# A change to a kernel

A Trainium2 kernel in Tile. Each change is traced through the code before it is run; then its result is given, and at the end why.

## The inputs

From the reference program:

~~~python
D_MODEL = 1024
BATCH = 1
SEQ = 256
DEPTH = 4
N_MIXERS = 3
N_RET = (DEPTH + 2) // 3
N_MOBA = (DEPTH + 1) // 3
N_DIFF = DEPTH // 3
RET_HEADS = 4
RET_DK = D_MODEL // RET_HEADS
RET_DV = 2 * RET_DK
RET_CHUNK = 128
ROPE_BASE = 10000.0
ATTN_HEADS = 16
HEAD_DIM = D_MODEL // ATTN_HEADS
MOBA_BLOCK = 256
MOBA_TOPK = 3
MOBA_Q_CHUNK = 16
DIFF_HEADS = ATTN_HEADS // 2
DIFF_V_DIM = 2 * HEAD_DIM
ATTN_Q_BLOCK = 128
REL_BUCKETS = 32
REL_MAX_EXACT = REL_BUCKETS // 2
REL_MAX_DISTANCE = 1024
D_FF = 4 * D_MODEL
EPS = 1e-6
NEG = -1e30
kernel_name = "hybrid_retention_moba_diffattn_trunk"
_drawn_inputs = setup_inputs
def setup_inputs(seed: int = 0) -> dict:
    key = jax.random.key(seed)
    ks = jax.random.split(key, 18)
    def nrm(k, shape, scale):
        return jax.random.normal(k, shape, jnp.float32) * scale
    D = D_MODEL
    ret_in = 2 * RET_HEADS * RET_DK + 2 * RET_HEADS * RET_DV
    return {
        "x": nrm(ks[0], (BATCH, SEQ, D), 1.0),
        "rel_bias": nrm(ks[1], (REL_BUCKETS, ATTN_HEADS), 0.5),
        "norm1": 1.0 + nrm(ks[2], (DEPTH, D), 0.02),
        "norm2": 1.0 + nrm(ks[3], (DEPTH, D), 0.02),
        "w_up": nrm(ks[4], (DEPTH, D, D_FF), D ** -0.5),
        "w_down": nrm(ks[5], (DEPTH, D_FF, D), D_FF ** -0.5),
        "ret_w_in": nrm(ks[6], (N_RET, D, ret_in), D ** -0.5),
        "ret_w_out": nrm(ks[7], (N_RET, RET_HEADS * RET_DV, D), (RET_HEADS * RET_DV) ** -0.5),
        "moba_w_in": nrm(ks[8], (N_MOBA, D, 3 * ATTN_HEADS * HEAD_DIM), D ** -0.5),
        "moba_q_norm": 1.0 + nrm(ks[9], (N_MOBA, HEAD_DIM), 0.02),
        "moba_k_norm": 1.0 + nrm(ks[10], (N_MOBA, HEAD_DIM), 0.02),
        "moba_w_out": nrm(ks[11], (N_MOBA, ATTN_HEADS * HEAD_DIM, D), (ATTN_HEADS * HEAD_DIM) ** -0.5),
        "diff_w_in": nrm(ks[12], (N_DIFF, D, 3 * ATTN_HEADS * HEAD_DIM), D ** -0.5),
        "diff_q_norm": 1.0 + nrm(ks[13], (N_DIFF, HEAD_DIM), 0.02),
        "diff_k_norm": 1.0 + nrm(ks[14], (N_DIFF, HEAD_DIM), 0.02),
        "diff_lambda": nrm(ks[15], (N_DIFF, 4, HEAD_DIM), 0.1),
        "diff_subln": 1.0 + nrm(ks[16], (N_DIFF, DIFF_V_DIM), 0.02),
        "diff_w_out": nrm(ks[17], (N_DIFF, DIFF_HEADS * DIFF_V_DIM, D), (DIFF_HEADS * DIFF_V_DIM) ** -0.5),
    }
def setup_inputs(seed=0):
    import zlib
    import numpy as np
    out = dict(_drawn_inputs(seed))
    spreads = {}
    factors = {'moba_q_norm': 8.0,
     'moba_k_norm': 8.0,
     'diff_q_norm': 8.0,
     'diff_k_norm': 8.0,
     'diff_subln': 8.0}
    for name, (base, spread) in spreads.items():
        noise = np.random.default_rng([zlib.crc32(name.encode()), seed]).standard_normal(out[name].shape)
        drawn = base * np.exp(spread * noise) if base else spread * noise
        out[name] = __import__('jax').numpy.asarray(drawn.astype(out[name].dtype))
    for name, factor in factors.items():
        out[name] = (out[name] * factor).astype(out[name].dtype)
    return out
~~~

## The kernel

This version passes the check below. Parts that the changes do not touch are left out, as marked.

~~~python
import math
from contextlib import ExitStack
import numpy as np
import concourse.bass as bass
import concourse.tile as tile
from concourse import mybir
from concourse._compat import with_exitstack
F32 = mybir.dt.float32
F32R = mybir.dt.float32r
I32 = mybir.dt.int32
AF = mybir.ActivationFunctionType
OP = mybir.AluOpType
AX = mybir.AxisListType
P = 128
S = 256
D = 1024
DEPTH = 4
DFF = 4096
KC = D // P
RH, RDK, RDV = 4, 256, 512
AH, HD = 16, 64
NB_REL = 32
EPS = 1e-6
# ... lines 24 to 41 stand in the diff
    pa = ctx.enter_context(tc.tile_pool(name="pa", bufs=4, space=PSUM))
# ... lines 43 to 55 stand in the diff
    def run_due():
        while True:
            due = [p for p in pending if p[0] <= clock[0]]
            if not due:
                return
            p = min(due, key=lambda p: p[:3])
            pending.remove(p)
            p[3](*p[4])
    def tick():
        clock[0] += 1
        run_due()
    def hi_lo(i, a, b, narrow):
        n = a * b
        hi = wp.tile([P, n], F32R, tag="hi", name="whi", bufs=NPC)
        odd = i % 2
# ... lines 71 to 76 stand in the diff
    def spec_a(w, base, pitch, c0):
        specs.append((ap2(w, base + c0, [[pitch, P], [P * pitch, 8], [1, 256]]), 8, 256))
    def spec_b(w, base, pitch, c0):
        for kh in range(2):
            specs.append((ap2(w, base + kh * 512 * pitch + c0,
                              [[pitch, P], [P * pitch, 4], [1, 512]]), 4, 512))
    def spec_o(w, base, r0):
        specs.append((ap2(w, base + r0 * D, [[D, P], [P * D, 2], [1, D]]), 2, D))
    def spec_mlp(l):
        def up(s):
            spec_a(w_up, l * D * DFF, DFF, s * 256)
        def down(s):
            spec_o(w_down, l * DFF * D, s * 256)
        up(0)
        for s in range(16):
            if s + 1 < 16:
                up(s + 1)
            down(s)
    for l in range(DEPTH):
# ... lines 96 to 114 left out
    def load_raw(part=0, of=1):
# ... lines 116 to 118 left out
        src, a, b = specs[i]
        if part == 0:
            raws[i] = rp.tile([P, a, b], F32, tag="raw", name="raw", bufs=NRAW)
        hs = slice(part * (a // of), (part + 1) * (a // of))
        nc.sync.dma_start(raws[i][:, hs, :], src[:, hs, :])
        if part == of - 1:
            nxt[0] += 1
    def parts(i, n):
        m = n if i > 3 else n // 2
        return [slice(c, c + m) for c in range(0, n, m)]
    def split_piece():
        i = nxt[1]
        r = i // 2
        if r >= len(specs):
            return
# ... lines 134 to 140 stand in the diff
    def split_lo():
        i = nxt[3]
        if i not in pieces:
            return
        nxt[3] += 1
        hi, lo, half = pieces[i]
        for part in parts(i, half.shape[1]):
            DVE.tensor_tensor(lo[:, part], half[:, part], hi[:, part].bitcast(F32), op=OP.subtract)
        pieces[i] = (hi, lo)
# ... lines 150 to 155 left out
                split_piece()
            if nxt[3] <= nxt[2] + al:
                split_lo()
            if (a, b) == (nxt[1], nxt[3]):
                return
    def take():
        p = pieces.pop(nxt[2])
# ... lines 163 to 187 stand in the diff
    load_raw(1, 2)
# ... lines 189 to 217 stand in the diff
    def wn(l, which, k):
# ... lines 219 to 225 stand in the diff
        for _ in range(3):
            eng.tensor_tensor(t, y, y, op=OP.mult)
            if eng is DVE:
                eng.scalar_tensor_tensor(t, t, -0.5, v, op0=OP.mult, op1=OP.mult)
                eng.scalar_tensor_tensor(y, t, 1.5, y, op0=OP.add, op1=OP.mult)
            else:
                eng.tensor_tensor(t, t, v, op=OP.mult)
                eng.tensor_scalar(t, t, -0.5, 1.5, op0=OP.mult, op1=OP.add)
                eng.tensor_tensor(y, t, y, op=OP.mult)
    st = {}
    def norm_new(mlp_in=False):
        n = KC * S
        lo = xp.tile([P, n + 48], F32R, tag="xlo", name="xlo")
        hi = xp.tile([P, n + 80], F32R, tag="xhi", name="xhi")
# ... lines 240 to 273 stand in the diff
        PE.matmul(ps, lhsT=al, rhs=bh, start=False, stop=last, skip_group_check=True)
    def mm_a(ps, half, first_of_phase=False):
        if not first_of_phase:
            advance()
        hi, lo = take()
        for m in range(2):
            for kk in range(4):
                k = half * 4 + kk
                passes(ps[:, m * S:(m + 1) * S], hi[:, kk, m * P:(m + 1) * P], lo[:, kk, m * P:(m + 1) * P],
                       st["hi"][:, k, :], st["lo"][:, k, :],
                       half == 0 and m == 0 and kk == 0, half == 1 and m == 1 and kk == 3)
                if first_of_phase and m == 0 and kk == 2:
                    tick()
        tick()
    def first_qk(ps):
# ... lines 289 to 307 stand in the diff
            ACT.activation(hi[:, kk], raw, AF.Copy)
            DVE.tensor_tensor(lo[:, kk], raw, hi[:, kk].bitcast(F32), op=OP.subtract)
        def meet(pr):
            ks = (2 * pr, 2 * pr + 1)
            hi, lo = pieces[pr // 2]
            for k in ks:
                for m in range(2):
                    mc = slice(m * P, (m + 1) * P)
                    pc = ps[:, m * S:(m + 1) * S]
                    PE.matmul(pc, lhsT=hi[:, k % 4, mc], rhs=st["hi"][:, k, :], start=k == 0 and m == 0, stop=False,
                              skip_group_check=True)
                    PE.matmul(pc, lhsT=hi[:, k % 4, mc], rhs=st["lo"][:, k, :], start=False, stop=False,
                              skip_group_check=True)
            for k in ks:
                for m in range(2):
                    mc = slice(m * P, (m + 1) * P)
                    PE.matmul(ps[:, m * S:(m + 1) * S], lhsT=lo[:, k % 4, mc], rhs=st["hi"][:, k, :], start=False,
                              stop=k == KC - 1 and m == 1, skip_group_check=True)
        turn(0)
# ... lines 327 to 332 stand in the diff
                nxt[1] = nxt[2] = nxt[3] = 2
                load_raw()
                for _ in range(2):
                    split_piece()
                    split_lo()
            if pr:
                tick()
        for i in range(2):
            pieces.pop(i)
    def mm_b(pst, q, first_of_phase=False):
        if not first_of_phase:
            advance()
        hi, lo = take()
        for kk in range(2):
            k = q * 2 + kk
            for t in range(2):
                tt = slice(t * P, (t + 1) * P)
                passes(pst[t], st["hi"][:, k, tt], st["lo"][:, k, tt], hi[:, kk, :], lo[:, kk, :],
# ... lines 351 to 402 stand in the diff
            U[s] = [(uh[:, m, :], ul[:, m, :]) for m in range(2)]
        def up(s):
            ps = aux_bank("up")
            mm_a(ps, 0, s == 0)
            mm_a(ps, 1)
            act_u(s, ps)
        up(0)
        acc = False
        for s in range(16):
            if s + 1 < 16:
                up(s + 1)
            if not acc:
                acc_new()
                acc = True
            if s < 14:
                for m in range(2):
                    out_piece(U[s][m], s == 0 and m == 0)
                del U[s]
# ... lines 421 to 429 stand in the diff
            kd = mp.tile([P, 8, S], F32, tag="kd", name="kd")
            ACT.dma_start(kd[:, 0:6, :], rd)
        cos_b = kd[:, 0:1, :].to_broadcast([P, 2, S])
        sin_b = kd[:, 1:2, :].to_broadcast([P, 2, S])
        def rotary(ps, dst):
            v = ps.rearrange("p (m s) -> p m s", m=2)
            a = mp.tile([P, 2, S], F32, tag="t2k", name="ra", bufs=4)
            b = mp.tile([P, 2, S], F32, tag="t2k", name="rb_", bufs=4)
            DVE.tensor_tensor(a, v, cos_b, op=OP.mult)
            DVE.tensor_tensor(b, v, sin_b, op=OP.mult)
            DVE.tensor_tensor(dst[:, 0, :], a[:, 0, :], b[:, 1, :], op=OP.subtract)
            DVE.tensor_tensor(dst[:, 1, :], b[:, 0, :], a[:, 1, :], op=OP.add)
        def scores(h, e):
            ps = aux_bank("s")
            qk = e["qk"]
            for jt, (o, n) in enumerate(((0, S), (P, P))):
                c0 = jt * S
                for c in range(2):
                    PE.matmul(ps[:, c0:c0 + n], lhsT=qk[:, 2 + c, jt * P:(jt + 1) * P],
                              rhs=qk[:, c, o:S], start=c == 0, stop=c == 1)
            s = mp.tile([P, GL], F32, tag="pe", name="s", bufs=9)
            for jt, n in ((0, S), (1, P)):
                c0 = jt * S
                DVE.scalar_tensor_tensor(s[:, c0:c0 + n], ps[:, c0:c0 + n], st["r2"][:, jt:jt + 1],
                                         kd[:, 2 + h, :n], op0=OP.mult, op1=OP.mult)
            s2 = mp.tile([P, 2, GL], F32R, tag="pe", name="s2", bufs=9)
            ACT.activation(s2[:, 0, :], s, AF.Copy)
            DVE.tensor_tensor(s2[:, 1, :], s, s2[:, 0, :].bitcast(F32), op=OP.subtract)
            e["s"] = s2
        def av(h, e):
            s, (vh, vl) = e["s"], e["v"]
            o = [aux_bank("o") for _ in range(2)]
            for i, (c0, kt, first, last) in enumerate(((0, 0, True, True), (P, 0, True, False), (S, 1, False, True))):
                cc = slice(c0, c0 + P)
                passes(o[min(i, 1)], s[:, 0, cc], s[:, 1, cc], vh[:, kt, :], vl[:, kt, :], first, last)
            so = small("so", [P, 2])
            for t in range(2):
                ACT.activation(junk[:, :512], o[t], AF.Square, accum_out=so[:, t:t + 1])
            m = small("om", [P, 2])
            POOL.tensor_tensor(m, so, st["r2"], op=OP.mult)
            POOL.tensor_scalar(m, m, 1.0 / RDV, EPS, op0=OP.mult, op1=OP.add)
            f = small("of", [P, 2])
            rsqrt(f, m, "of", POOL)
# ... lines 473 to 479 stand in the diff
                DVE.scalar_tensor_tensor(g[:, t, :], pst[t], r, g[:, t, :], op0=OP.mult, op1=OP.mult)
            e["g"] = g
        def gated(h, e, t):
            go = mp.tile([P, 512], F32, tag="t2k", name="go", bufs=4)
            DVE.scalar_tensor_tensor(go, e["o"][t], e["f"][:, t:t + 1], e["g"][:, t, :],
# ... lines 485 to 493 stand in the diff
            v = ps.rearrange("p (i s) -> p i s", i=4)
            hi = OT[h][0][:, :, t * P:(t + 1) * P]
            lo = OT[h][1][:, :, t * P:(t + 1) * P]
            ACT.activation(hi, v, AF.Copy)
# ... lines 498 to 504 stand in the diff
                if l == 0 and h == 0 and w == 0:
                    first_qk(ps)
                else:
                    mm_a(ps, 0, h == 0 and w == 0)
                    mm_a(ps, 1)
                rotary(ps, qk[:, 2 * w:2 * w + 2, :])
            later(2, scores, h, e)
            for w in range(2):
                pst = [mm_bank("vg") for _ in range(2)]
                for q in range(4):
# ... lines 515 to 522 stand in the diff
                        DVE.tensor_tensor(vl[:, t, :], pst[t], vh[:, t, :].bitcast(F32), op=OP.subtract)
                    e["v"] = vh, vl
                    later(1, av, h, e)
                else:
                    gate(h, e, pst)
                    for t in range(2):
                        gated(h, e, t)
                        later(2, to_feat, h, e, t)
        acc_new()
# ... lines 532 to 538 stand in the diff
        bk = mp.tile([NB_REL, GL], F32, tag="pe", name="bk", bufs=9)
        POOL.dma_start(bk, c_bucket)
        msk = mp.tile([AH, GL], F32, tag="pe", name="msk", bufs=9)
        POOL.dma_start(msk, bass.AP(tensor=c_mask.tensor, offset=c_mask.offset, ap=[[0, AH], [1, GL]]))
        ps = aux_bank("gps")
        PE.matmul(ps[:AH, :GL], lhsT=rb, rhs=bk, start=True, stop=True)
        gs = mp.tile([AH, GL], F32, tag="pe", name="gs", bufs=9)
        DVE.tensor_tensor(gs, ps[:AH, :GL], msk, op=OP.add)
        POOL.dma_start(g, gs)
        for b in range(4):
            BT[b] = op_.tile([P, 4, S], F32, tag="ot%d" % b if b < 2 else "ol%d" % (b - 2), name="bt")
            POOL.dma_start(BT[b], bass.AP(tensor=g.tensor, offset=g.offset + b * 4 * GL,
                                          ap=[[1, P], [GL, 4], [1, S]]))
    def lambda_full():
        lam = mp.tile([P, 4, HD], F32, tag="pe", name="lam", bufs=9)
        POOL.dma_start(lam, bass.AP(tensor=diff_lambda.tensor, offset=diff_lambda.offset,
                                    ap=[[0, P], [HD, 4], [1, HD]]))
        d = small("ld", [P, 2])
        for i in range(2):
            DVE.scalar_tensor_tensor(junk[:, :HD], lam[:, 2 * i, :], 1.0, lam[:, 2 * i + 1, :],
                                     op0=OP.mult, op1=OP.mult, accum_out=d[:, i:i + 1])
        ACT.activation(d, d, AF.Exp)
        nl = const.tile([P, 1], F32, name="nl")
        DVE.tensor_tensor(nl, d[:, 1:2], d[:, 0:1], op=OP.subtract)
        DVE.tensor_scalar(nl, nl, -lam_init, None, op0=OP.add)
        st["nl"] = nl
    def attention(l):
# ... lines 566 to 578 stand in the diff
            lambda_full()
# ... lines 580 to 586 stand in the diff
            em = small("qem", [P, 2])
            POOL.tensor_scalar(em, st["me"], EPS, None, op0=OP.mult)
            for t in range(2):
                sq = mp.tile([P, 512], F32, tag="t2k", name="sq", bufs=4)
                ACT.activation(sq, pst[t], AF.Square)
                DVE.tensor_reduce(ss[:, t, :], sq.rearrange("p (h d) -> p h d", d=HD), axis=AX.X, op=OP.add)
            for t in range(2):
                DVE.tensor_scalar(m[:, t, :], ss[:, t, :], 1.0 / HD, em[:, t:t + 1], op0=OP.mult, op1=OP.add)
            f = small("qf", [P, 2, 8])
            if not isk:
                rsqrt(f, m, "qf", POOL)
            later(0 if isk else 2, qk_scale, b, isk, pst, m, f)
        def qk_scale(b, isk, pst, m, f):
            if isk:
                rsqrt(f, m, "qf", DVE)
            qn = []
            for t in range(2):
                o = mp.tile([P, 512], F32, tag="t2k", name="qn", bufs=4)
                DVE.tensor_tensor(o.rearrange("p (h d) -> p h d", d=HD),
                                  pst[t].rearrange("p (h d) -> p h d", d=HD),
                                  f[:, t, :].unsqueeze(2).to_broadcast([P, 8, HD]), op=OP.mult)
                qn.append(o)
            later(3 if isk else 2, qk_t, b, isk, qn)
        def qk_t(b, isk, qn):
            for t in range(2):
                ps = aux_bank("qkT")
                for i in range(4):
                    PE.transpose(ps[:, i * P:(i + 1) * P], qn[t][:, i * P:(i + 1) * P], ident)
                v = ps.rearrange("p (i s) -> p i s", i=4)
                tt = slice(t * P, (t + 1) * P)
# ... lines 617 to 629 stand in the diff
                for hh in range(2):
                    hd = slice(hh * HD, (hh + 1) * HD)
                    PE.matmul(banks[hh][:, qt * P:qt * P + n], lhsT=QT[b][hd, i, qt * P:(qt + 1) * P],
                              rhs=KT[b][hd, i, :n], start=True, stop=True, skip_group_check=True)
            for qt in range(2):
                n = (qt + 1) * P
                e = E[qt]
                for hh in range(2):
                    h = 2 * p + hh
# ... lines 639 to 646 stand in the diff
            rs = small("rs", [P, 2, 2])
            DVE.reciprocal(rs, sm)
            if diff:
                c = small("dc", [P, 2])
                DVE.scalar_tensor_tensor(c, sm[:, :, 0], st["nl"], rs[:, :, 1], op0=OP.mult, op1=OP.mult)
                for qt in range(2):
                    DVE.scalar_tensor_tensor(E[qt][:, 0, :], E[qt][:, 1, :], c[:, qt:qt + 1], E[qt][:, 0, :],
                                             op0=OP.mult, op1=OP.add)
            else:
                for qt in range(2):
                    for hh in range(2):
                        DVE.tensor_scalar(E[qt][:, hh, :], E[qt][:, hh, :], rs[:, qt, hh:hh + 1], None, op0=OP.mult)
            later(2, probs_t, p, E)
        def probs_t(p, E):
            PT[p] = []
            pp = mp.tile([P, 2, GL], F32, tag="pe", name="pT", bufs=9)
            for hh in range(1 if diff else 2):
                ps = aux_bank("pT")
# ... lines 665 to 677 left out
        def av_moba(p):
            ps = aux_bank("oT")
            for kt in range(2):
                for hh in range(2):
                    c0 = (2 * p + hh) * HD
                    PE.matmul(ps[hh * HD:(hh + 1) * HD, kt * P:S], lhsT=V[kt][:, c0:c0 + HD],
                              rhs=PT[p][hh][:, kt * S:kt * P + S], start=kt == 0, stop=kt == 1,
                              skip_group_check=True)
            b, i = divmod(p, 4)
            hi, lo = OT[b][0][:, i, :], OT[b][1][:, i, :]
            ACT.activation(hi, ps[:, :S], AF.Copy)
            DVE.tensor_tensor(lo, ps[:, :S], hi.bitcast(F32), op=OP.subtract)
        def av_diff(b):
# ... lines 691 to 693 left out
            for i in range(4):
# ... lines 695 to 699 left out
                vs = slice(p * P, (p + 1) * P)
                PE.matmul(ps[:, 0], lhsT=s[:, 0:P], rhs=V[0][:, vs], start=True, stop=True)
                PE.matmul(ps[:, 1], lhsT=s[:, P:S], rhs=V[0][:, vs], start=True, stop=False)
                PE.matmul(ps[:, 1], lhsT=s[:, S:GL], rhs=V[1][:, vs], start=False, stop=True)
                if i % 2 == 1:
                    for j in (i - 1, i):
                        for qt in range(2):
                            ACT.activation(junk[:, :P], banks[-1][:, j % 2, qt], AF.Square,
                                           accum_out=so[:, j, qt:qt + 1])
                POOL.tensor_copy(sums[:, i, :], SM[p][:, :, 0])
            m = small("om", [P, 4, 2])
            POOL.tensor_tensor(m, sums, sums, op=OP.mult)
            POOL.tensor_scalar(m, m, EPS, None, op0=OP.mult)
            POOL.tensor_scalar(so, so, 1.0 / P, None, op0=OP.mult)
            POOL.tensor_tensor(m, m, so, op=OP.add)
            f = small("of", [P, 4, 2])
            rsqrt(f, m, "of", POOL)
# ... lines 717 to 723 stand in the diff
        def od_t(p, on):
            ps = aux_bank("oT")
            for qt in range(2):
                PE.transpose(ps[:, qt * P:(qt + 1) * P], on[:, qt, :], ident)
            b, i = divmod(p, 4)
            hi, lo = OT[b][0][:, i, :], OT[b][1][:, i, :]
            ACT.activation(hi, ps[:, :S], AF.Copy, scale=qsc[:, 2:3])
            DVE.scalar_tensor_tensor(lo, ps[:, :S], qsc[:, 2:3], hi.bitcast(F32), op0=OP.mult, op1=OP.subtract)
        for idx, (kind, b) in enumerate(((0, 0), (1, 0), (0, 1), (1, 1), (2, 0), (2, 1))):
            pst = [mm_bank("qkv") for _ in range(2)]
# ... lines 734 to 737 left out
            if kind < 2:
                later(1, qk_norm, b, kind, pst)
            else:
                for t in range(2):
                    ACT.activation(V[t][:, b * 512:(b + 1) * 512], pst[t], AF.Copy, scale=st["r"][:, t:t + 1])
            tick()
        acc_new()
# ... lines 745 to 751 stand in the diff
    later(14, head_weights)
    for l in range(DEPTH):
        if l % 3 == 0:
            retention(l)
        else:
# ... lines 757 to 765 stand in the diff
    inv = f(10000.0) ** (-np.arange(0, RDK, 2, dtype=f) / f(RDK))
    ang = (np.arange(S, dtype=f)[None, :] * inv[:, None]).astype(f)
    rot = np.stack([np.cos(ang), np.sin(ang)]).astype(f)
    rel = np.arange(S)[None, :] - np.arange(P)[:, None]
    lg = np.log(f(1.0) - f(2.0) ** (f(-5.0) - np.arange(RH, dtype=f))).astype(np.float64)
    decay = np.where(rel[None] >= 0, np.exp(np.maximum(rel, 0)[None] * lg[:, None, None]), 0.0) * RDK ** -0.5
    dist = np.arange(GL) - 127
    n = np.maximum(dist, 0)
    nf = np.maximum(n, 1).astype(f)
    large = 16 + (np.log(nf / f(16)) / f(math.log(64.0)) * f(16)).astype(np.int32)
    bkt = np.where(n < 16, n, np.minimum(large, NB_REL - 1))
    onehot = ((np.arange(NB_REL)[:, None] == bkt[None]) & (dist >= 0)[None]).astype(f)
    mask = np.where(dist >= 0, 0.0, NEG).astype(f)[None]
    return {"c_ident": ident, "c_rd": np.concatenate([rot, decay.astype(f)]), "c_bucket": onehot, "c_mask": mask}
def kernel(**inputs):
    import concourse.bacc as _bacc
# ... lines 782 to 794 stand in the diff
~~~

## The check

Each version is built for the chip and then run in the instruction-level simulator with its race detector on. The run must end, and the outputs must be finite and agree with the reference within bounds. A version can fail by a data race, a semaphore race, a deadlock, NaN or inf, wrong values, a read of memory that it has not written, or a refusal by the build. The simulator fills memory that was never written with NaN and refuses most reads of bytes that still belong to an earlier tile. Tile gives a tile its slot at its first write; tiles of one tag take their slots in the order in which the code first writes them, while other ready work may be reordered; a deadlock over slots is found when the kernel is built.

## Change 1, to the kernel above

~~~diff
--- before.py
+++ after.py
@@ -24,18 +24,17 @@
 NEG = -1e30
 GL = 384
 @with_exitstack
-def trunk(ctx, tc, x_in, rel_bias, norm1, norm2, w_up, w_down, ret_w_in, ret_w_out,
-          moba_w_in, moba_q_norm, moba_k_norm, moba_w_out,
-          diff_w_in, diff_q_norm, diff_k_norm, diff_lambda, diff_subln, diff_w_out,
+def trunk(ctx, tc, x_t, cols, rel_bias, w_up, w_down, ret_w_in, ret_w_out, moba_w_in, moba_w_out,
+          diff_w_in, diff_lambda, diff_w_out,
           c_ident, c_rd, c_bucket, c_mask, out):
     nc = tc.nc
     PE, ACT, DVE, POOL = nc.tensor, nc.scalar, nc.vector, nc.gpsimd
     PSUM = bass.MemoryType.PSUM
     const = ctx.enter_context(tc.tile_pool(name="const", bufs=1))
+    xp = ctx.enter_context(tc.tile_pool(name="xp", bufs=1))
+    wp = ctx.enter_context(tc.tile_pool(name="wp", bufs=1))
+    up_ = ctx.enter_context(tc.tile_pool(name="up", bufs=1))
     op_ = ctx.enter_context(tc.tile_pool(name="op", bufs=1))
-    xp = ctx.enter_context(tc.tile_pool(name="xp", bufs=1))
-    up_ = ctx.enter_context(tc.tile_pool(name="up", bufs=1))
-    wp = ctx.enter_context(tc.tile_pool(name="wp", bufs=1))
     mp = ctx.enter_context(tc.tile_pool(name="mp", bufs=1))
     rp = ctx.enter_context(tc.tile_pool(name="rp", bufs=1))
     pm = ctx.enter_context(tc.tile_pool(name="pm", bufs=4, space=PSUM))
@@ -43,13 +42,14 @@
     dram = ctx.enter_context(tc.tile_pool(name="dram", bufs=1, space=bass.MemoryType.DRAM))
     ctx.enter_context(tc.manual_schedule())
     NRAW, NPC = 3, 6
+    GAP_UP, GAP_MP = 112, 8
     def mm_bank(name):
         return pm.tile([P, 512], F32, tag="mm", name=name)
     def aux_bank(name):
         return pa.tile([P, 512], F32, tag="aux", name=name)
     pending = []
     clock = [0, 0]
-    ORDER = {"av_moba": 0, "av_diff": 0, "probs_t": 1, "softmax": 2, "qk_t": 4, "qk_norm": 5}
+    ORDER = {"av_moba": 0, "av_diff": 0, "probs_t": 1, "softmax": 2, "logits": 2.5, "qk_t": 4, "qk_norm": 5}
     def later(n, fn, *a):
         clock[1] += 1
         pending.append((clock[0] + n, ORDER.get(fn.__name__, 3), clock[1], fn, a))
@@ -71,6 +71,10 @@
         lo = wp.tile([P, n + (32 if odd else 96)], F32R, tag="lo%d" % (i % NPC), name="wlo", bufs=1)
         o = 0 if odd == narrow else (32 if odd else 96)
         return (t.rearrange("p (a b) -> p a b", a=a) for t in (hi, lo[:, o:o + n]))
+    def p4k(name, dt=F32):
+        return up_.tile([P, 1152], dt, tag="p4k", name=name, bufs=6)
+    def p4k_at(name, a, dt=F32):
+        return p4k(name, dt)[:, 16:1040].rearrange("p (a b) -> p a b", a=a)
     specs = []
     def ap2(w, off, dims):
         return bass.AP(tensor=w.tensor, offset=w.offset + off, ap=dims)
@@ -134,7 +138,7 @@
         nxt[1] += 1
         _, a, b = specs[r]
         half = raws[r][:, (i % 2) * (a // 2):(i % 2 + 1) * (a // 2), :]
-        hi, lo = hi_lo(i, a // 2, b, a == 8)
+        hi, lo = hi_lo(i, a // 2, b, a != 4)
         for part in parts(i, a // 2):
             ACT.activation(hi[:, part], half[:, part], AF.Copy)
         pieces[i] = (hi, lo, half)
@@ -163,25 +167,30 @@
         nxt[2] += 1
         return p
     ident = const.tile([P, P], F32, name="ident")
-    rows = mp.tile([32, P], F32, tag="t2k", name="rows", bufs=4)
-    X = const.tile([P, 2, D], F32, name="X")
-    xf = x_in.rearrange("b s d -> (b s) d")
+    X = const.tile([P, KC, S], F32, name="X")
+    xv = x_t.rearrange("(k p) s -> p k s", p=P)
+    W = const.tile([P, 96], F32, name="W")
+    r2b = const.tile([P, S], F32, name="r2b")
+    ones = const.tile([P, P], F32, name="ones")
+    for t, n in ((up_, GAP_UP), (op_, 0), (mp, GAP_MP)):
+        if n:
+            fill = t.tile([P, n], F32, name="fill")
+            nc.vector.memset(fill[:, 0:1], 0.0)
     warm = const.tile([P, 1], F32, name="warm")
-    junk = const.tile([P, D], mybir.dt.bfloat16, name="junk")
+    junk = const.tile([P, 512], mybir.dt.bfloat16, name="junk")
     kd0 = mp.tile([P, 8, S], F32, tag="kd", name="kd")
     rd = c_rd.rearrange("a p s -> p a s")
     pad8 = mp.tile([P, 8], F32, name="pad8")
     nc.vector.memset(pad8, 0.0)
     DVE.memset(junk, 0.0)
     DVE.memset(warm, 0.0)
-    xv = xf.rearrange("(t p) d -> p t d", p=P)
-    ACT.dma_start(rows, norm1.rearrange("l (c p) -> (l c) p", p=P))
-    nc.sync.dma_start(X[:, :, 0:S], xv[:, :, 0:S])
-    ACT.dma_start(ident, c_ident)
+    DVE.memset(ones, 1.0)
+    ACT.dma_start(W, cols)
+    nc.sync.dma_start(X[:, 0:2, :], xv[:, 0:2, :])
     load_raw(0, 4)
     ACT.activation(warm, warm, AF.Copy)
     for i in range(1, 4):
-        nc.sync.dma_start(X[:, :, i * S:(i + 1) * S], xv[:, :, i * S:(i + 1) * S])
+        nc.sync.dma_start(X[:, 2 * i:2 * i + 2, :], xv[:, 2 * i:2 * i + 2, :])
         load_raw(i, 4)
     load_raw(0, 2)
     nc.sync.dma_start(kd0[:, 0:2, :], rd[:, 0:2, :])
@@ -189,29 +198,16 @@
     for i in range(2):
         load_raw(i, 2)
     nc.sync.dma_start(kd0[:, 2:6, :], rd[:, 2:6, :])
+    ACT.dma_start(ident, c_ident)
     hot = aux_bank("hot")
     for _ in range(9):
         PE.matmul(hot, lhsT=junk[:, :P], rhs=junk[:, :512], start=True, stop=True)
     rb = const.tile([NB_REL, AH], F32, name="rb")
-    rows2 = mp.tile([64, P], F32, tag="t2k", name="rows2", bufs=4)
     def small_loads():
         POOL.dma_start(rb, rel_bias)
-        POOL.memset(rows2, 0.0)
-        POOL.dma_start(rows2[0:32, :], norm2.rearrange("l (c p) -> (l c) p", p=P))
-        for i, w in enumerate((moba_q_norm, moba_k_norm, diff_q_norm, diff_k_norm)):
-            for g in range(2):
-                POOL.dma_start(rows2[32 + i:33 + i, g * HD:(g + 1) * HD], w)
-        POOL.dma_start(rows2[36:37, :], diff_subln)
-    W = const.tile([P, 96], F32, name="W")
-    wps = aux_bank("wps")
-    PE.transpose(wps[:, :32], rows, ident[:32, :32])
-    DVE.tensor_copy(W[:, :32], wps[:, :32])
     qsc = const.tile([P, 4], F32, name="qsc")
     lam_init = 0.8 - 0.6 * math.exp(-0.3 * 2)
     def head_weights():
-        wps2 = aux_bank("wps2")
-        PE.transpose(wps2[:, :64], rows2, ident[:64, :64])
-        DVE.tensor_copy(W[:, 32:96], wps2[:, :64])
         DVE.tensor_scalar(qsc[:, 0:1], W[:, 64:65], HD ** -0.5, None, op0=OP.mult)
         DVE.tensor_scalar(qsc[:, 1:2], W[:, 66:67], HD ** -0.5, None, op0=OP.mult)
         DVE.tensor_scalar(qsc[:, 2:3], W[:, 68:69], 1.0 - lam_init, None, op0=OP.mult)
@@ -219,7 +215,7 @@
         c = 32 * which + l * KC + k
         return W[:, c:c + 1]
     def small(name, shape):
-        return mp.tile(shape, F32, tag="sm_" + name, name=name, bufs=3)
+        return mp.tile(shape, F32, tag="sm_" + name, name=name, bufs=4 if name == "nm" else 3)
     def rsqrt(y, v, name, eng):
         t = small(name + "_t", list(v.shape))
         eng.tensor_scalar(y.bitcast(I32), v.bitcast(I32), -0.5, 1597463007.0, op0=OP.mult, op1=OP.add)
@@ -240,34 +236,41 @@
         oh, ol = (64, 48) if mlp_in else (80, 0)
         st["hi"] = hi[:, oh:oh + n].rearrange("p (k s) -> p k s", k=KC)
         st["lo"] = lo[:, ol:ol + n].rearrange("p (k s) -> p k s", k=KC)
-    def norm_quarter(l, which, c, t):
-        tt = slice(t * P, (t + 1) * P)
-        for pair in range(2):
-            ps = aux_bank("xt")
-            for i in range(2):
-                k = c * 4 + pair * 2 + i
-                PE.transpose(ps[:, i * P:(i + 1) * P], X[:, t, k * P:(k + 1) * P], ident)
-            for i in range(2):
-                k = c * 4 + pair * 2 + i
-                ACT.activation(st["hi"][:, k, tt], ps[:, i * P:(i + 1) * P], AF.Copy, scale=wn(l, which, k))
-            for i in range(2):
-                k = c * 4 + pair * 2 + i
-                DVE.scalar_tensor_tensor(st["lo"][:, k, tt], ps[:, i * P:(i + 1) * P], wn(l, which, k),
-                                         st["hi"][:, k, tt].bitcast(F32), op0=OP.mult, op1=OP.subtract)
+    def norm_part(l, which, q):
+        for k in (2 * q, 2 * q + 1):
+            ACT.activation(st["hi"][:, k, :], X[:, k, :], AF.Copy, scale=wn(l, which, k))
+        for k in (2 * q, 2 * q + 1):
+            DVE.scalar_tensor_tensor(st["lo"][:, k, :], X[:, k, :], wn(l, which, k),
+                                     st["hi"][:, k, :].bitcast(F32), op0=OP.mult, op1=OP.subtract)
+    def squares(q):
+        sq = mp.tile([P, 512], F32, tag="sq4" if q else "ssum", name="sq", bufs=3 if q else 1)
+        ACT.activation(sq, X[:, 2 * q:2 * q + 2, :].rearrange("p k s -> p (k s)"), AF.Square)
+        st["sq", q] = sq
     def rms(which):
-        ss = small("ss", [P, 2])
+        ss = st["sq", 0]
+        for q in range(1, 4):
+            DVE.tensor_tensor(ss, ss, st["sq", q], op=OP.add)
+        DVE.tensor_tensor(ss[:, :S], ss[:, :S], ss[:, S:], op=OP.add)
+        later(1, rms_sum, which, ss)
+    def rms_sum(which, ss):
+        ps = aux_bank("ms")
+        if which == 1:
+            PE.matmul(ps[:, :S], lhsT=ones, rhs=ss[:, :S], start=True, stop=True)
+            DVE.tensor_scalar(r2b, ps[:, :S], 1.0 / D, EPS, op0=OP.mult, op1=OP.add)
+            DVE.reciprocal(r2b, r2b)
+            return
         for t in range(2):
-            ACT.activation(junk, X[:, t, :], AF.Square, accum_out=ss[:, t:t + 1])
+            PE.matmul(ps[:, t:t + 1], lhsT=ss[:, t * P:(t + 1) * P], rhs=ones[:, 0:1], start=True, stop=True,
+                      skip_group_check=True)
         me = small("me", [P, 2])
-        POOL.tensor_scalar(me, ss, 1.0 / D, EPS, op0=OP.mult, op1=OP.add)
+        DVE.tensor_scalar(me, ps[:, 0:2], 1.0 / D, EPS, op0=OP.mult, op1=OP.add)
         st["me"] = me
         r2 = small("r2", [P, 2])
         DVE.reciprocal(r2, me)
         st["r2"] = r2
-        if which == 0:
-            r = small("r", [P, 2])
-            rsqrt(r, me, "r", POOL)
-            st["r"] = r
+        r = small("r", [P, 2])
+        rsqrt(r, me, "r", POOL)
+        st["r"] = r
     def passes(ps, ah, al, bh, bl, first, last):
         PE.matmul(ps, lhsT=ah, rhs=bh, start=first, stop=False, skip_group_check=True)
         PE.matmul(ps, lhsT=ah, rhs=bl, start=False, stop=False, skip_group_check=True)
@@ -289,19 +292,7 @@
         for i in range(2):
             pieces[i] = tuple(hi_lo(i, 4, S, True))
         def turn(pr):
-            bank = aux_bank("xt")
-            for i in range(2):
-                for t in range(2):
-                    c0 = i * S + t * P
-                    k = 2 * pr + i
-                    PE.transpose(bank[:, c0:c0 + P], X[:, t, k * P:(k + 1) * P], ident)
-            for i in range(2):
-                k = 2 * pr + i
-                ACT.activation(st["hi"][:, k, :], bank[:, i * S:(i + 1) * S], AF.Copy, scale=wn(0, 0, k))
-            for i in range(2):
-                k = 2 * pr + i
-                DVE.scalar_tensor_tensor(st["lo"][:, k, :], bank[:, i * S:(i + 1) * S], wn(0, 0, k),
-                                         st["hi"][:, k, :].bitcast(F32), op0=OP.mult, op1=OP.subtract)
+            norm_part(0, 0, pr)
             hi, lo = pieces[pr // 2]
             kk = slice(pr % 2 * 2, pr % 2 * 2 + 2)
             raw = raws[0][:, 2 * pr:2 * pr + 2, :]
@@ -327,6 +318,9 @@
         turn(1)
         for pr in range(4):
             meet(pr)
+            if pr == 3:
+                for q in range(4):
+                    squares(q)
             if pr < 2:
                 turn(pr + 2)
             if pr == 2:
@@ -351,52 +345,53 @@
                        q == 0 and kk == 0, q == 3 and kk == 1)
             if first_of_phase and kk == 0:
                 tick()
-    QUARTERS = ((0, 0), (0, 1), (1, 0), (1, 1))
     def acc_new():
-        st["acc"] = {q: mm_bank("acc") for q in QUARTERS}
-    def mm_o(q, piece, src, first, last):
-        c, t = q
+        st["acc"] = [mm_bank("acc") for _ in range(4)]
+    def mm_o(c, piece, src, first, last):
         hi, lo = piece
         uh, ul = src
-        tt = slice(t * P, (t + 1) * P)
-        cc = slice(c * 512, (c + 1) * 512)
-        passes(st["acc"][q], uh[:, tt], ul[:, tt], hi[:, 0, cc], lo[:, 0, cc], first, last)
+        cc = slice(c * P, (c + 1) * P)
+        half = slice(c % 2 * S, (c % 2 + 1) * S)
+        passes(st["acc"][c // 2][:, half], hi[:, 0, cc], lo[:, 0, cc], uh, ul, first and c % 2 == 0, last and c % 2 == 1)
     def out_piece(src, first):
         advance()
         pc = take()
-        for q in QUARTERS:
-            mm_o(q, pc, src, first, False)
+        for c in range(KC):
+            mm_o(c, pc, src, first, False)
         tick()
-    def finish(srcs, r2, nxt_norm):
+    def finish(srcs, mlp_out, nxt_norm):
         advance(4, 4)
         pcs = [take() for _ in srcs]
         if nxt_norm is not None:
             norm_new(nxt_norm[1] == 1)
-        for q in QUARTERS:
+        for q in range(4):
             for i, (pc, src) in enumerate(zip(pcs, srcs)):
-                mm_o(q, pc, src, False, i == len(srcs) - 1)
-            c, t = q
-            xs = X[:, t, c * 512:(c + 1) * 512]
-            ps = st["acc"][q]
-            if r2 is None:
+                for c in (2 * q, 2 * q + 1):
+                    mm_o(c, pc, src, False, i == len(srcs) - 1)
+            xs = X[:, 2 * q:2 * q + 2, :]
+            ps = st["acc"][q].rearrange("p (k s) -> p k s", k=2)
+            if mlp_out:
+                sc = mp.tile([P, 2, S], F32, tag="t2k", name="sc", bufs=4)
+                DVE.tensor_tensor(sc, ps, r2b.unsqueeze(1).to_broadcast([P, 2, S]), op=OP.mult)
+                DVE.tensor_tensor(xs, xs, sc, op=OP.add)
+            else:
                 DVE.tensor_tensor(xs, ps, xs, op=OP.add)
+            if nxt_norm is None:
+                nc.sync.dma_start(out.rearrange("(k p) s -> p k s", p=P)[:, 2 * q:2 * q + 2, :], xs)
             else:
-                DVE.scalar_tensor_tensor(xs, ps, r2[:, t:t + 1], xs, op0=OP.mult, op1=OP.add)
-            if nxt_norm is None:
-                nc.sync.dma_start(out.rearrange("b s d -> (b s) d")[t * P:(t + 1) * P, c * 512:(c + 1) * 512], xs)
-            else:
-                later(2, norm_quarter, nxt_norm[0], nxt_norm[1], c, t)
+                norm_part(nxt_norm[0], nxt_norm[1], q)
+                squares(q)
             tick()
         if nxt_norm is not None:
-            later(3, rms, nxt_norm[1])
+            later(1, rms, nxt_norm[1])
     def mlp(l):
         U = {}
         def act_u(s, ps):
             u = mp.tile([P, 512], F32, tag="t2k", name="u", bufs=4)
             ACT.activation(u, ps, AF.Relu)
             DVE.scalar_tensor_tensor(u, ps, 0.0, u, op0=OP.max, op1=OP.mult)
-            uu = up_.tile([P, 4, S], F32R, tag="p4k", name="uu", bufs=6)
-            uh, ul = uu[:, 0:2, :], uu[:, 2:4, :]
+            uu = p4k("uu", F32R)
+            uh, ul = (uu[:, o:o + 512].rearrange("p (m s) -> p m s", m=2) for o in (0, 576))
             uf = u.rearrange("p (m s) -> p m s", m=2)
             ACT.activation(uh, uf, AF.Copy)
             DVE.tensor_tensor(ul, uf, uh.bitcast(F32), op=OP.subtract)
@@ -421,9 +416,13 @@
             elif s == 14:
                 out_piece(U[s][0], False)
             else:
-                finish([U[14][1]] + U[15], st["r2"], (l + 1, 0) if l + 1 < DEPTH else None)
+                finish([U[14][1]] + U[15], True, (l + 1, 0) if l + 1 < DEPTH else None)
     def retention(l):
-        OT = {}
+        OH = [op_.tile([P, 4, S], F32R, tag="ot%d" % h, name="oh") for h in range(RH)]
+        if l == 0:
+            fill = op_.tile([P, 64], F32, name="fill")
+            nc.vector.memset(fill[:, 0:1], 0.0)
+        OT = list(zip(OH, [op_.tile([P, 4, S], F32R, tag="ol%d" % h, name="ol") for h in range(RH)]))
         if l == 0:
             kd = kd0
         else:
@@ -473,7 +472,7 @@
             POOL.tensor_tensor(f, f, st["r"], op=OP.mult)
             e["o"], e["f"] = o, f
         def gate(h, e, pst):
-            g = up_.tile([P, 2, 512], F32, tag="p4k", name="g", bufs=6)
+            g = p4k_at("g", 2)
             for t in range(2):
                 r = st["r"][:, t:t + 1]
                 ACT.activation(g[:, t, :], pst[t], AF.Sigmoid, scale=r)
@@ -485,9 +484,6 @@
                                      op0=OP.mult, op1=OP.mult)
             e["go", t] = go
         def to_feat(h, e, t):
-            if h not in OT:
-                OT[h] = (op_.tile([P, 4, S], F32R, tag="ot%d" % h, name="oh"),
-                         op_.tile([P, 4, S], F32R, tag="ol%d" % h, name="ol"))
             ps = aux_bank("oT")
             for i in range(4):
                 PE.transpose(ps[:, i * P:(i + 1) * P], e["go", t][:, i * P:(i + 1) * P], ident)
@@ -498,7 +494,7 @@
             DVE.tensor_tensor(lo, v, hi.bitcast(F32), op=OP.subtract)
         for h in range(RH):
             e = {}
-            qk = up_.tile([P, 4, S], F32, tag="p4k", name="qk", bufs=6)
+            qk = p4k_at("qk", 4)
             e["qk"] = qk
             for w in range(2):
                 ps = aux_bank("qk")
@@ -515,8 +511,8 @@
                     mm_b(pst, q)
                     tick()
                 if w == 0:
-                    vh = up_.tile([P, 2, 512], F32R, tag="p4k", name="vh", bufs=6)
-                    vl = up_.tile([P, 2, 512], F32R, tag="p4k", name="vl", bufs=6)
+                    vh = p4k_at("vh", 2, F32R)
+                    vl = p4k_at("vl", 2, F32R)
                     for t in range(2):
                         ACT.activation(vh[:, t, :], pst[t], AF.Copy)
                     for t in range(2):
@@ -532,7 +528,7 @@
         for c in range(13):
             h, i = divmod(c, 4)
             out_piece((OT[h][0][:, i, :], OT[h][1][:, i, :]), c == 0)
-        finish([(OT[3][0][:, i, :], OT[3][1][:, i, :]) for i in (1, 2, 3)], None, (l, 1))
+        finish([(OT[3][0][:, i, :], OT[3][1][:, i, :]) for i in (1, 2, 3)], False, (l, 1))
     BT = {}
     def build_bias():
         g = dram.tile([AH, GL], F32, name="gd")
@@ -566,13 +562,13 @@
         diff = l % 3 == 2
         if not BT:
             build_bias()
-        QT = [up_.tile([P, 4, S], F32, tag="p4k", name="qT", bufs=6) for _ in range(2)]
+        QT = [p4k_at("qT", 4) for _ in range(2)]
         kt2 = mp.tile([P, 2, 4, S], F32, tag="kd", name="kT")
         KT = [kt2[:, b] for b in range(2)]
         t0 = clock[0]
         def at(tk, fn, *a):
             later(max(t0 + 1 + tk - clock[0], 0), fn, *a)
-        V = [up_.tile([P, D], F32, tag="p4k", name="vt", bufs=6) for _ in range(2)]
+        V = [p4k("vt")[:, 16:1040] for _ in range(2)]
         OT = [(op_.tile([P, 4, S], F32R, tag="ot%d" % (2 + b), name="oh"),
                op_.tile([P, 4, S], F32R, tag="ol%d" % (2 + b), name="ol")) for b in range(2)]
         if diff:
@@ -580,7 +576,7 @@
         qs = qsc[:, 1:2] if diff else qsc[:, 0:1]
         ks = W[:, 67:68] if diff else W[:, 65:66]
         PT, SM = {}, {}
-        SM0, AV0 = ((12, 13, 14, 15), (19, 19, 20, 21)), (20, 24)
+        LG, EX, AV0 = ((12, 13, 14, 15), (19, 19, 20, 21)), ((12, 13, 14, 15), (20, 20, 21, 21)), (20, 24)
         def qk_norm(b, isk, pst):
             ss = small("qss", [P, 2, 8])
             m = small("qm", [P, 2, 8])
@@ -617,13 +613,12 @@
                 ACT.activation((KT if isk else QT)[b][:, :, tt], v, AF.Copy, scale=ks if isk else qs)
             if isk:
                 for i in range(4):
-                    at(SM0[b][i], softmax, b, i)
-        def softmax(b, i):
-            p = b * 4 + i
+                    at(LG[b][i], logits, b, i)
+        def logits(b, i):
             nm = small("nm", [P, 2, 2])
-            sm = mp.tile([P, 2, 2], F32, tag="smx", name="sm", bufs=12)
             ee = mp.tile([P, 2 * GL], F32, tag="pe", name="e", bufs=9)
             E = [ee[:, 0:S].rearrange("p (h k) -> p h k", h=2), ee[:, S:].rearrange("p (h k) -> p h k", h=2)]
+            p = b * 4 + i
             banks = [aux_bank("sc") for _ in range(2)]
             for qt in range(2):
                 n = (qt + 1) * P
@@ -639,8 +634,13 @@
                     DVE.tensor_tensor_reduce(e[:, hh, :], banks[hh][:, qt * P:qt * P + n],
                                              BT[h // 4][:, h % 4, n - 1::-1],
                                              -1.0, 3e38, OP.add, OP.min, accum_out=nm[:, qt, hh:hh + 1])
-                    ACT.activation(e[:, hh, :], e[:, hh, :], AF.Exp, bias=nm[:, qt, hh:hh + 1], scale=-1.0,
-                                   accum_out=sm[:, qt, hh:hh + 1])
+            at(EX[b][i], softmax, p, E, nm)
+        def softmax(p, E, nm):
+            sm = mp.tile([P, 2, 2], F32, tag="smx", name="sm", bufs=12)
+            for qt in range(2):
+                for hh in range(2):
+                    e = E[qt][:, hh, :]
+                    ACT.activation(e, e, AF.Exp, bias=nm[:, qt, hh:hh + 1], scale=-1.0, accum_out=sm[:, qt, hh:hh + 1])
             SM[p] = sm
             later(1, probs, p, E, sm)
         def probs(p, E, sm):
@@ -717,7 +717,7 @@
             later(2, od_scale, b, banks, f)
         def od_scale(b, banks, f):
             for i in range(4):
-                on = mp.tile([P, 2, P], F32, tag="on", name="on", bufs=4)
+                on = mp.tile([P, 2, P], F32, tag="t2k", name="on", bufs=4)
                 for qt in range(2):
                     DVE.tensor_scalar(on[:, qt, :], banks[i // 2][:, i % 2, qt], f[:, i, qt:qt + 1], None, op0=OP.mult)
                 later(1 + i // 2, od_t, b * 4 + i, on)
@@ -745,7 +745,7 @@
         srcs = [(OT[c // 4][0][:, c % 4, :], OT[c // 4][1][:, c % 4, :]) for c in range(8)]
         for c in range(5):
             out_piece(srcs[c], c == 0)
-        finish(srcs[5:], None, (l, 1))
+        finish(srcs[5:], False, (l, 1))
     norm_new()
     later(3, rms, 0)
     later(4, small_loads)
@@ -757,9 +757,16 @@
             attention(l)
         mlp(l)
     assert not pending and not pieces, (pending, pieces)
-_INS = ["x", "rel_bias", "norm1", "norm2", "w_up", "w_down", "ret_w_in", "ret_w_out",
-        "moba_w_in", "moba_q_norm", "moba_k_norm", "moba_w_out",
-        "diff_w_in", "diff_q_norm", "diff_k_norm", "diff_lambda", "diff_subln", "diff_w_out"]
+_INS = ["rel_bias", "w_up", "w_down", "ret_w_in", "ret_w_out", "moba_w_in", "moba_w_out",
+        "diff_w_in", "diff_lambda", "diff_w_out"]
+def _cols(inputs):
+    w = np.zeros((P, 96), np.float32)
+    for i, n in enumerate(("norm1", "norm2")):
+        w[:, 32 * i:32 * i + 32] = np.asarray(inputs[n]).reshape(DEPTH * KC, P).T
+    for i, n in enumerate(("moba_q_norm", "moba_k_norm", "diff_q_norm", "diff_k_norm")):
+        w[:, 64 + i] = np.tile(np.asarray(inputs[n])[0], 2)
+    w[:, 68] = np.asarray(inputs["diff_subln"])[0]
+    return w
 def _consts():
     f = np.float32
     ident = np.eye(P, dtype=f)
@@ -782,13 +789,14 @@
     from concourse.bass_utils import run_bass_kernel_spmd as _run
     nc = _bacc.Bacc("TRN2", target_bir_lowering=False, num_devices=1)
     arrays, args = {}, []
-    given = [(n, inputs[n]) for n in _INS] + list(_consts().items())
+    given = [("x_t", np.asarray(inputs["x"])[0].T), ("cols", _cols(inputs))]
+    given += [(n, inputs[n]) for n in _INS] + list(_consts().items())
     for name, a in given:
         a = np.ascontiguousarray(a)
         arrays[f"in_{name}_dram"] = a
         args.append(nc.dram_tensor(f"in_{name}_dram", a.shape, mybir.dt.from_np(a.dtype), kind="ExternalInput").ap())
-    args.append(nc.dram_tensor("out_0_dram", (1, S, D), F32, kind="ExternalOutput").ap())
+    args.append(nc.dram_tensor("out_0_dram", (D, S), F32, kind="ExternalOutput").ap())
     with tile.TileContext(nc) as tc:
         trunk(tc, *args)
     r = _run(nc, [arrays], core_ids=[0])
-    return r.results[0]["out_0_dram"]
+    return np.ascontiguousarray(np.asarray(r.results[0]["out_0_dram"]).T)[None]
~~~

### Trace

1. Hunks in order.
- Signature: `x_t` [1024,256] and `cols` [128,96] replace `x` and the norm vectors; pools reordered.
- `GAP_UP`, `GAP_MP`; `ORDER` gains `logits` at 2.5.
- `p4k` tile [P,1152], bufs 6; `p4k_at` views columns 16:1040.
- `hi_lo` gets `a != 4`.
- `X` becomes [P,8,256]; new `r2b`, `ones`, `fill` tiles; `junk` is [P,512]; `W` is loaded by DMA; `ident` is loaded later.
- `rows`, `rows2`, `wps`, `wps2` removed.
- `nm` has bufs 4.
- `norm_part`, `squares` (tags `ssum` 1 slot, `sq4` 3 slots), `rms`, `rms_sum` (aux bank).
- `turn` calls `norm_part`; `squares` at `pr == 3`.
- `mm_o` operands swapped, two halves per acc bank; `finish` scales by `r2b`.
- `uu` at offsets 0 and 576; `OT` declared up front.
- `softmax` split into `logits` and `softmax`; `on` moves to `t2k`.
- Host: `_cols`, transposes in and out.

2. Views. `16:1040` is 1024 wide inside 1152; `576:1088` fits. `W` columns: norm1 `reshape(32,128).T` puts l*8+k at 0..31, norm2 at 32..63, matching `wn`; columns 64..68 match `qsc` and `ks`. One DMA writes all 96 columns. `hi_lo` changes only for `a == 2`: the offset is 0 or the pad, inside `n + pad`, and `half` is [P,1,1024], so `hi[:, 0, cc]` exists for c = 0..7.

3. Can two groups in one acc bank clear each other? First piece: c=0 has `start = first and c % 2 == 0` true on its first pass, c=1 never. The Trainium skill, "PSUM — Partial Sum Buffer", states that the first matmul clears the bits of the whole bank and that a later group on disjoint columns then overwrites. Columns 0:256 and 256:512 are disjoint, all 128 partitions, and matmuls run in program order. Later pieces add. The product is W[128 k, 128 features].T by u[128 k, 256 tokens], feature-major like `X[:, c, :]`; `passes` gives Wh·uh, Wh·ul, Wl·uh.

4. Norm arithmetic. `squares(q)` covers chunks 2q, 2q+1; three adds and the fold `ss[:, :S] + ss[:, S:]` leave per-partition sums, disjoint halves. `ones.T @ ss` gives each token's sum on every partition; `r2b = 1/(mean+EPS)`, one PSUM input to `tensor_tensor(sc, ps, r2b…)`. For `which == 0`, `ss[:, tP:].T @ ones[:, 0:1]` puts tokens on partitions; the second `start=True` clears bits only, and column 0 keeps its data. Operands are F32, so the float32r pairing is not involved. `r2b` is written two ticks after the mixer's `finish`, over thirty ticks before the MLP's `finish` reads it, and rewritten only in the next layer.

5. Are the squares traced before the first `rms`? `later(3, rms, 0)` is due at clock 3. In `first_qk` the tick runs `if pr`: clock 1 after pr=1, 2 after pr=2, 3 after pr=3. `squares(0..3)` come inside pr=3 before that tick, so `st["sq", 0]` exists. `rms_sum` is due at 4.

6. Is `st["r"]` set before its first reader? Layer 0: w=1 `mm_a` twice gives clocks 4 and 5; `rms_sum` runs at 4; `scores` at 7. Layer 3: `finish` ends at T, `rms` due T+1. `mm_a(ps, 0, True)` ticks twice: `rms` at T+1, `rms_sum` at T+2; `scores` later. Attention: lines 734 to 737 are left out. `mm_b` with `first_of_phase` ticks once; `qk_norm` is due one tick after `later(1, …)`, so `rms` fires on the first tick, `rms_sum` on the second, and at equal due times its order 3 precedes `qk_norm`'s 5. With the first tick inside `mm_b`, `st["me"]` is new at `qk_norm`. Without it and without a tick in the left-out lines `qk_norm` would run at T+1; the old `later(3, rms, …)` passed. The new T+2 is earlier.

7. Aux slots with the new `ms` bank. Layer 0: `hot` 0, `qk` 1; `rotary` reads `qk` right after `first_qk`; second `qk` 2, `ms` 3. In the MLP: `up0`, `ms`, `up1`, `up2`; the fifth reuses a slot whose readers were traced long before. `ms` is read at once on DVE. Removing the `xt` banks only lowers demand.

8. `sq4` has three tiles per norm in three slots and `ssum` one; `rms` reads all at T+1 and `rms_sum` reads `ss` at T+2, before the next `finish`.

9. Does splitting `softmax` overfill a tag? b=0: `logits` at 12..15 each call `at` with delay 0, and `run_due` loops, so `softmax` follows in the same tick. b=1: `logits` for i=0,1 at 19. At 20, `softmax` (2) for p=4,5 precedes `logits` i=2 (2.5). At 21: `softmax` p=6, `logits` i=3, `softmax` p=7. `nm`: tile 4 reuses tile 0's slot, read at 12; tile 6 reuses tile 2's; four slots suffice. `banks` are read within `logits`, as before. `ee` allocation ticks are unchanged, so tag `pe` sees the same `ee` writes, with `probs` for p=4,5 at 21 (was 20), `probs_t` 23; p=6,7 `probs` 22, `probs_t` 24 (p=7 unchanged, p=6 was 23).

10. `AV0` at 24 needs `PT[6]`, `PT[7]`. `ORDER` puts `av_*` (0) before `probs_t` (1) at tick 24. In the passing code p=7 already had `probs_t` at 24; lines 665 to 677, which schedule `av`, are left out. With per-pair offsets from `probs_t`, p=6 is not decidable from the printed lines.
`pe` count at 21, assuming `pT` of b=0 still live: `ee` 4..7 is four, `pT` 0..3 four, eight of nine. At 23 two `pT` arrive; b=0's `av` runs from 20, freeing those slots.

11. `on` in `t2k`. `od_scale` writes four tiles into four slots, read by `od_t` one and two ticks later. b=0: about tick 22; the `qn` of the last key block were read by `qk_t` by tick 19, since it schedules `logits` at 19. b=1: next user is the MLP's `u`, since `finish(…, False, …)` allocates no `sc`; `srcs[4..7]` need those `od_t` first. No slot is claimed ahead of its reader.
`sc` in the MLP's `finish`: each `u` is consumed inside `act_u`, and each `sc` by the next line.

12. `OT` declared early in `retention`: slots come at first write in `to_feat`, as before; `BT` on `ot0/1`, `ol0/1` is finished by layer 3. `ident` is first read in `to_feat`, after its tracked DMA.

13. Space, bytes per partition. Added: `p4k` 6×512 = 3072; `ssum`+`sq4` 8192; `r2b` 1024; `ones` 512; fills 448+32+256 = 736; `nm` one small slot. Removed: `junk` 1024, `on` 4096, the three small `ss` slots. Net about +8.4 KiB. Printed tiles: raw 24, hi 24, lo 25.5, xhi/xlo 16.5, p4k 27, op 32.3, kd 8, pe 27, t2k 8, squares 8, X 8, const about 3.5: near 212 KiB, if each raw tile is 2048 floats. "SBUF — State Buffer" gives 224 KiB active, about 208 after the descriptor scratch. The old total by the same count is 203.4. Exact: 24576+24576+26112 (lo: 3×4224+3×4480)+16896+28096+33024+8192+27648+8192+8192+64+8192+W 384+r2b 1024+ones 512+junk 1024+ident 512 = 217216, above about 212,800 before small tiles. The limit under this builder's scratch size is not printed; the skill page's figure is the only one available.

14. Weighing. The dataflow closes; the riskiest access is the odd half of an acc bank written without `start`, closed by `first and c % 2 == 0`. The space sum exceeds 208 KiB by over 4 KiB, met at build, before any run. It would fit only with a smaller scratch. The forecast is a refusal for lack of SBUF space.

Verdict before the run: the build refuses it (chance of passing: 42 in 100).

### Result

The version was refused by the build.

~~~text
ValueError: Not enough space for pool "rp" with 24 kb per partition, max_allocated=0 in MemoryType.SB. There was 17.09375 kb per partition left
  Pool allocated at kernel.py:39
  line 800, in kernel: trunk(tc, *args)
~~~

## Trying a fix

Step 13 found it: pool `rp` asks for 24 kb and 17.09375 kb are left, so 6.90625 kb are missing. The separate tags `ssum` and `sq4` take 8 kb. The existing nine `pe` slots of 3072 bytes are idle at every norm and can hold these tiles.

~~~diff
--- before.py
+++ after.py
@@ -244,5 +244,5 @@
                                      st["hi"][:, k, :].bitcast(F32), op0=OP.mult, op1=OP.subtract)
     def squares(q):
-        sq = mp.tile([P, 512], F32, tag="sq4" if q else "ssum", name="sq", bufs=3 if q else 1)
+        sq = mp.tile([P, 512], F32, tag="pe", name="sq", bufs=9)
         ACT.activation(sq, X[:, 2 * q:2 * q + 2, :].rearrange("p k s -> p (k s)"), AF.Square)
         st["sq", q] = sq
~~~

Removing two tags frees 8 kb, so 25.09375 kb face the 24 kb request. A square tile needs 2048 of a slot's 3072 bytes. Before `rms_sum`, at most four square tiles meet the three of `build_bias` or one `lam`, seven of nine slots; `logits` starts ten ticks later. The remaining risk is a fault hidden by the space refusal, chiefly the attention schedule around the left-out `av` lines, where pair 6's `probs_t` moved to tick 24. Chance of passing: 75 in 100.

The patched version passed the check.

The pass confirms that the pools now fit and that the later schedule holds in the simulator; nothing was run on a chip. The patch cures the fault for the check and gives up only the separate square slots. Adding each square tile to a running sum inside `squares` would be another way to need fewer slots; it was not tried. "idle at every norm" is false: `build_bias` and `lambda_full` write `pe` tiles while squares are live. "ten ticks later" should be eleven after `rms_sum`. The doubt about `av` rested on left-out lines.

## Why change 1 failed

The deciding rule is the build's: every SBUF pool must fit in what the pools opened before it leave. `rp` did not grow. It fitted before the change because the pools ahead of it were 8416 bytes smaller, small tiles aside. A tile in an existing tag costs no space while it is no larger than that tag's slot.

On a chip. The build refuses this version, so no program exists and nothing reaches a chip.

The trace in hindsight. Step 13 decided it: the sum 217216 recounts correctly, and the message confirms the assumed size of `rp`. Two figures there are false: "Net about +8.4 KiB", since 8416 bytes are 8.2 KiB, and "The old total by the same count is 203.4"; 217216 − 8416 = 208800 bytes, 203.9 KiB. The excess of about 4,400 bytes over about 212,800 understates the real 7072; the rest is likely small tiles and padding. Step 14's doubt about a smaller scratch is settled: the limit was not high enough.

Steps 6, 10 and 11 rested on left-out lines. The patched version keeps that `logits`/`softmax` timing, `on` in `t2k` and the acc halves of step 3, and passes, so these hold in the simulator there. Step 8's slot count fell away with the two tags.

To carry over. When a change adds tile tags, raises `bufs` or widens slots in a kernel already near the usable SBUF size, add up slot bytes × `bufs` for every added, changed and removed tag and compare the net with the remaining slack. The pool named in the refusal may be an unchanged one that is merely allocated last.
